# A change to a kernel

A Trainium2 kernel in raw Bass. Each change is traced through the code before it is run; then its result is given, and at the end why.

## The inputs

From the reference program:

~~~python
D_MODEL = 1024
BATCH = 1
SEQ = 512
DEPTH = 1
HEAD_DIM = 64
MOBA_HEADS = 8
MOBA_BLOCK = 256
MOBA_TOPK = 3
SWA_Q_HEADS = 8
SWA_KV_HEADS = 2
SWA_WINDOW = 128
N_REL_BUCKETS = 32
REL_MAX_DISTANCE = 2048
D_FF = 4 * D_MODEL
Q_CHUNK = 128
NORM_EPS = 1e-6
MOBA_WIDTH = MOBA_HEADS * HEAD_DIM
SWA_Q_WIDTH = SWA_Q_HEADS * HEAD_DIM
SWA_KV_WIDTH = SWA_KV_HEADS * HEAD_DIM
N_ATTN_HEADS = MOBA_HEADS + SWA_Q_HEADS
IN_WIDTH = 3 * MOBA_WIDTH + SWA_Q_WIDTH + 2 * SWA_KV_WIDTH + 2 * D_MODEL
kernel_name = "hybrid_moba_swa_gated_block"
_drawn_inputs = setup_inputs
def setup_inputs(seed: int = 0) -> dict:
    key = jax.random.key(seed)
    ks = jax.random.split(key, 20)
    f32 = jnp.float32
    nrm = lambda k, shape, s: jax.random.normal(k, shape, f32) * s
    return {
        "x": nrm(ks[0], (BATCH, SEQ, D_MODEL), 1.0),
        "rel_bias": nrm(ks[1], (N_REL_BUCKETS, N_ATTN_HEADS), 0.5),
        "g_mix": 1.0 + nrm(ks[2], (DEPTH, D_MODEL), 0.02),
        "w_in": nrm(ks[3], (DEPTH, D_MODEL, IN_WIDTH), D_MODEL ** -0.5),
        "b_gate": nrm(ks[4], (DEPTH, 2 * D_MODEL), 0.02),
        "q_norm_a": 1.0 + nrm(ks[5], (DEPTH, HEAD_DIM), 0.02),
        "k_norm_a": 1.0 + nrm(ks[6], (DEPTH, HEAD_DIM), 0.02),
        "q_norm_b": 1.0 + nrm(ks[7], (DEPTH, HEAD_DIM), 0.02),
        "k_norm_b": 1.0 + nrm(ks[8], (DEPTH, HEAD_DIM), 0.02),
        "sinks": nrm(ks[9], (DEPTH, SWA_Q_HEADS), 0.5),
        "w_branch_a": nrm(ks[10], (DEPTH, MOBA_WIDTH, D_MODEL), MOBA_WIDTH ** -0.5),
        "w_branch_b": nrm(ks[11], (DEPTH, SWA_Q_WIDTH, D_MODEL), SWA_Q_WIDTH ** -0.5),
        "w_out": nrm(ks[12], (DEPTH, D_MODEL, D_MODEL), D_MODEL ** -0.5),
        "g_ffn": 1.0 + nrm(ks[13], (DEPTH, D_MODEL), 0.02),
        "w_ff1": nrm(ks[14], (DEPTH, D_MODEL, D_FF), D_MODEL ** -0.5),
        "w_ff2": nrm(ks[15], (DEPTH, D_FF, D_MODEL), D_FF ** -0.5),
    }
def setup_inputs(seed=0):
    import zlib
    import numpy as np
    out = dict(_drawn_inputs(seed))
    spreads = {}
    factors = {'g_mix': 8.0,
     'b_gate': 8.0,
     'q_norm_a': 8.0,
     'k_norm_a': 8.0,
     'q_norm_b': 8.0,
     'k_norm_b': 8.0,
     'sinks': 29.841,
     'g_ffn': 8.669}
    for name, (base, spread) in spreads.items():
        noise = np.random.default_rng([zlib.crc32(name.encode()), seed]).standard_normal(out[name].shape)
        drawn = base * np.exp(spread * noise) if base else spread * noise
        out[name] = __import__('jax').numpy.asarray(drawn.astype(out[name].dtype))
    for name, factor in factors.items():
        out[name] = (out[name] * factor).astype(out[name].dtype)
    return out
~~~

## The kernel

This version passes the check below. Parts that the changes do not touch are left out, as marked.

~~~python
import numpy as np
import concourse.bass as bass
from concourse import mybir
from contextlib import ExitStack
D, S, HD, DFF = 1024, 512, 64, 4096
P = 128
KT = D // P
QT = S // P
NBUCKET, MAXDIST, WINDOW = 32, 2048, 128
EPS = 1e-6
MASK = -1e30
NH = 16
N_QKV, N_GATE, N_BRANCH, N_OUT = 18, 16, 8, 8
G_GATE = N_QKV
G_BRANCH = G_GATE + N_GATE
G_OUT = G_BRANCH + N_BRANCH
G_FF = G_OUT + N_OUT
CHUNKS, TILES = 8, 4
N_FF = CHUNKS * TILES
G_DOWN = G_FF + N_FF
N_SLABS = G_DOWN + N_FF
# ... lines 22 to 27 stand in the diff
QKV_KIND = ["va"] * N_VA + ["k", "q", "q", "q", "q"] + ["k", "q"] * 4 + ["v"]
QKV_TILE = [None] * N_VA + [0, 1, 2, 3, 4] + [5, 9, 6, 10, 7, 11, 8, 12] + [0]
FIRST_A = 9
Y_B, Y_A = 1, 9
C_MIX, C_FFN, C_BGATE, C_NORM, C_SINK, N_PAR = 0, 8, 16, 32, 36, 44
T_A, T_B, N_TAB = 0, 640, 1024
B11, B12, B21, B22 = range(4)
PRODUCTS = 7
X_BANK, Z_BANK, Y_BANK = 0, 2, 4
BANK_OF = [X_BANK, Z_BANK, Y_BANK, X_BANK, Z_BANK, Y_BANK, Z_BANK]
READ_LAST = [3, 6, 5, 0, 1, 2, 4]
OPENS = (0, 1, 2)
SUM_OF = [None, 1, 3, 0, 3, 1, 2]
SLOT = [0, 1, 2, 3, 0, 1, 2]
FREED_BY = [4, 5, 6, 3, 0, 1, 2]
# ... lines 43 to 47 left out
LAST_T_UNITS, LAST_B_UNITS = (1, 6), (0, 2, 3, 4, 5)
STEPS = 4 * NH // 2
def norm_column(slab):
    return C_NORM + (0 if slab < FIRST_A else 2) + (QKV_KIND[slab] == "q")
def build(nc, x_t, slabs, params, table, onehot, tab_dram, out):
    F32, R = mybir.dt.float32, mybir.dt.float32r
    ALU, ACT = mybir.AluOpType, mybir.ActivationFunctionType
    ctx = ExitStack()
    with ctx:
        def sb(name, shape, dt):
            return ctx.enter_context(nc.sbuf_tensor(name, shape, dt))
        def two(name, shape):
            at = nc.sbuf_base
            first = sb(name, shape, R)
            return first, nc.alloc_sbuf_tensor_at(name + "_again", shape, F32, offset=at)
        def sem(name):
            return ctx.enter_context(nc.semaphore(name))
        w_raw = sb("w_raw", [P, RAW, D], F32)
        w_hi, w_lo = sb("w_hi", [P, WS, D], R), sb("w_lo", [P, WS, D], R)
        x_hi, x_hi_again = two("x_hi", [P, KT, S])
        x_lo, x_lo_again = two("x_lo", [P, KT, S])
        qk_hi, qk_hi_again = two("qk_hi", [P, 13, S])
        qk_lo, qk_lo_again = two("qk_lo", [P, 13, S])
        v_parts = sb("v_parts", [P, 5, D], R)
        vb_parts = v_parts[:, 0, :].rearrange("p (r a d) -> p r a d", r=QT, a=4)
        va_parts = v_parts[:, 1:5, :].rearrange("p j n -> p (j n)").rearrange(
            "p (r t a d) -> p r t a d", r=QT, t=4, a=4)
        va_hi_part = [va_parts[:, r, :, :, :].rearrange("p t a d -> p (t a) d")[:, 0::2, :] for r in range(QT)]
        va_lo_part = [va_parts[:, r, :, :, :].rearrange("p t a d -> p (t a) d")[:, 1::2, :] for r in range(QT)]
        store = sb("store", [P, 16, S], F32)
        pt_hi = sb("pt_hi", [P, QT, S], R)
        pt_lo, pt_lo_again = two("pt_lo", [P, QT, S])
        y_both = sb("y_both", [P, S], F32)
        probs = sb("probs", [P, 4, S], F32)
        bias_m = sb("bias_m", [P, 4, S], F32)
        r_all = sb("r_all", [P, S], F32)
        ident = sb("ident", [P, P], F32)
        ones = sb("ones", [P, 1], F32)
        head_ones = pt_lo[:, 1, 0:P]
        par = sb("par", [P, N_PAR], F32)
        softmax = sb("softmax", [P, 3, 8], F32)
# ... lines 89 to 120 left out
        slab_2, slab_3 = (G_FF + 2) % WS, (G_FF + 3) % WS
        last_from = unit_from[:6] + [raw_b[B11]]
        last_hi = [unit_hi[0], w_hi[:, slab_2, :], w_hi[:, slab_3, :], unit_hi[3], unit_hi[1], unit_hi[2], unit_hi[0]]
        last_lo = [unit_lo[0], w_lo[:, slab_2, :], w_lo[:, slab_3, :], unit_lo[3], unit_lo[1], unit_lo[2], unit_lo[0]]
        def w_slot(k, c):
            return last_hi[k] if isinstance(c, int) and c == CHUNKS - 1 and k in (1, 2) else None
        def unit_at(k, c):
            if isinstance(c, int) and c == CHUNKS - 1:
# ... lines 129 to 135 left out
        a11, a12, a21, a22 = u_block(0, 0), u_block(1, 0), u_block(0, 1), u_block(1, 1)
        s_2, s_3 = halves(x_lo_again[:, 7, :]), halves(x_hi_again[:, 7, :])
        s_4 = halves(y_both[:, :])
        u_from = [a11, s_2, a21, a12, s_3, s_4, a22]
        sums = [[store[:, 8 + 2 * (m + 2 * (j // 2)) + j % 2, :] for m in range(2)] for j in range(4)]
        common = [pt_lo_again[:, 2 + m, :] for m in range(2)]
        x1_rows = store[:, 8:16, :].rearrange("p (t a) n -> p t (a n)", a=2)
        ms2, r2 = softmax[:, 0, 0:QT], softmax[:, 1, 0:QT]
        arrived = [sem(f"slab_arrived{i}") for i in range(RAW)]
        x_arrived = [sem(f"x_arrived{i}") for i in range(KT)]
        par_arrived = sem("par_arrived")
        tab_arrived = sem("tab_arrived")
        tab_stored = sem("tab_stored")
        bias_arrived = [sem(f"bias_arrived{i}") for i in range(4)]
        out_stored = sem("out_stored")
# ... lines 151 to 156 stand in the diff
        xsq_ready, xsum_ready = sem("xsq_ready"), sem("xsum_ready")
        va_hi_ready, va_lo_ready = sem("va_hi_ready"), sem("va_lo_ready")
        r_col_ready = sem("r_col_ready")
        xsum_hi_ready, xsum_lo_ready = sem("xsum_hi_ready"), sem("xsum_lo_ready")
        first_arrived = [sem("first_arrived0"), sem("first_arrived1")]
        first_ready = sem("first_ready")
        rest_ready = sem("rest_ready")
        ms_done, ms_ready, r_root_ready, r_ready = (sem(n) for n in ("ms_done", "ms_ready", "r_root_ready", "r_ready"))
        tab_done, tab_copied = sem("tab_done"), sem("tab_copied")
        hot_ready, tabw_hi_ready, tabw_lo_ready = sem("hot_ready"), sem("tabw_hi_ready"), sem("tabw_lo_ready")
        pre_ready, pre_v_ready = sem("pre_ready"), sem("pre_v_ready")
        sq_ready, ss_done, ss_read = sem("sq_ready"), sem("ss_done"), sem("ss_read")
        sq_lo_ready = sem("sq_lo_ready")
        root_ready, fix_ready = sem("root_ready"), sem("fix_ready")
# ... lines 171 to 176 left out
        pv_done, y_part_ready, y_sum_ready = sem("pv_done"), sem("y_part_ready"), sem("y_sum_ready")
        y_hi_ready, y_lo_ready = sem("y_hi_ready"), sem("y_lo_ready")
        gate_ready = sem("gate_ready")
        part_ready, m_ready = sem("part_ready"), sem("m_ready")
        m_hi_ready, m_lo_ready = sem("m_hi_ready"), sem("m_lo_ready")
        x2_arrived = [sem(f"x2_arrived{i}") for i in range(KT)]
        x1_hi_ready, x1_lo_ready = sem("x1_hi_ready"), sem("x1_lo_ready")
        x1t_done, x1_rows_ready = sem("x1t_done"), sem("x1_rows_ready")
        ms2_ready, r2_ready = sem("ms2_ready"), sem("r2_ready")
        relu_ready, u_ready, s_ready = sem("relu_ready"), sem("u_ready"), sem("s_ready")
        u_hi_ready, u_lo_ready = sem("u_hi_ready"), sem("u_lo_ready")
        b_arrived = [sem(f"b_arrived{i}") for i in range(4)]
        t_ready, t_lo_ready, b_lo_ready = sem("t_ready"), sem("t_lo_ready"), sem("b_lo_ready")
        unit_hi_ready = sem("unit_hi_ready")
# ... lines 191 to 196 stand in the diff
            return sum(kind == "v" for kind in QKV_KIND[:slab])
        def read(g):
            return g - N_QKV + 1
        def acc(g):
            return bank[(0, 1, 2, 6, 7)[g % 5]]
        def is_v(g):
            return QKV_KIND[g] == "v"
        N_QK, N_V = qk_count(N_QKV), v_count(N_QKV)
        LAST_Q, LAST_V = N_QKV - 2, N_QKV - 1
        def ss_bank(n):
            return bank[3 + n % 2] if n < N_QK - 1 else acc(LAST_Q - 2)
        def va_tile(r):
            return acc(r)[:, :].rearrange("p (h d) -> p h d", h=2 * N_VA)
        def key_tiles(i, qt):
# ... lines 211 to 262 left out
        def unit_count(k, c):
            order = LAST_UNITS if isinstance(c, int) and c == CHUNKS - 1 else range(PRODUCTS)
# ... lines 265 to 269 left out
        def freed_count(k, c):
            by = (LAST_FREED_BY if isinstance(c, int) and c == CHUNKS - 1 else FREED_BY)[k]
# ... lines 272 to 274 left out
        def tokens(j, m):
            return m + 2 * (j // 2)
        HALVES = [slice(0, S // 2), slice(S // 2, S)]
        def factor(j, m):
            t = tokens(j, m)
            return r2[:, t:t + 1]
        def load_first(engine, g):
            engine.dma_start(w_raw[:, g, 0:FIRST * P], slabs[g][:, 0:FIRST * P]).then_inc(first_arrived[g], 16)
        def load_rest(engine, g):
            engine.dma_start(w_raw[:, g, FIRST * P:D], slabs[g][:, FIRST * P:D]).then_inc(arrived[g], 16)
        block = ctx.enter_context(nc.Block())
        @block.sync
        def _(sp):
            def load_slab(g):
                if g >= RAW:
# ... lines 290 to 295 stand in the diff
            def load_bias(i):
                if i >= 4:
                    sp.wait_ge(max_ready, 8 * (i // 2 - 1))
                else:
                    sp.wait_ge(tab_stored, 16)
                at, n = (T_B, 2 * P) if i < 8 else (T_A, S)
                src = bass.AP(tensor=tab_dram.tensor, offset=i * N_TAB + at, ap=[[1, P], [1, n]])
                sp.dma_start(bias_m[:, i % 4, 0:n], src).then_inc(bias_arrived[i % 4], 16)
            sp.dma_start(par[:, :], params).then_inc(par_arrived, 16)
            for k in range(KT):
                if k == 4:
                    load_first(sp, 1)
                    load_rest(sp, 1)
                sp.dma_start(store[:, k, :], x_t[k]).then_inc(x_arrived[k], 16)
            sp.dma_start(hot, onehot).then_inc(tab_arrived, 16)
            sp.dma_start(tabw[0:NBUCKET, :], table).then_inc(tab_arrived, 16)
            def load_down(b, src):
                sp.dma_start(raw_b[b], src).then_inc(b_arrived[b], 16)
            def slab_of(c, g):
                if isinstance(c, int):
                    return slabs[c * TILES + g]
                at = sp.snap(c * TILES + g)
                return slabs[bass.ds(at, 1)].rearrange("a p n -> (a p) n")
            for g in range(2, G_FF + AHEAD):
                if g == 16:
                    sp.wait_ge(tab_copied, 2)
                    sp.dma_start(tab_dram, tab).then_inc(tab_stored, 16)
                if g == 17:
                    for i in range(4):
                        load_bias(i)
                if g >= G_GATE + 7 and (g - G_GATE - 3) % 2 == 0 and g - G_GATE - 3 < NH:
                    load_bias(g - G_GATE - 3)
                    load_bias(g - G_GATE - 2)
                if G_BRANCH + 6 <= g < G_OUT + 6:
                    n = g - G_BRANCH - 6
                    sp.wait_ge(acc_read, read(G_BRANCH + n))
                    sp.dma_start(store[:, n, :], x_t[n]).then_inc(x2_arrived[n], 16)
                if G_OUT + 5 <= g < G_OUT + 9:
                    if g == G_OUT + 5:
                        sp.wait_ge(max_ready, 2 * STEPS)
                        sp.wait_ge(slab_done, G_OUT)
                    b = (B11, B12, B22, B21)[g - G_OUT - 5]
                    load_down(b, slabs[G_DOWN + b])
# ... lines 339 to 345 stand in the diff
                sp.wait_ge(done, count)
                load_down(b, src)
            def loads(c, ups):
                for j in ups:
                    load_up(j, c)
                reload(B11, product_done, product_count(2, 1, c), c)
                reload(B12, product_done, product_count(4, 1, c), c)
                reload(B22, b_lo_ready, c * 3 + 3, c)
                reload(B21, t_lo_ready, c * 4 + 4, c)
            with sp.Fori(0, CHUNKS - 2) as c:
                loads(c, range(AHEAD, AHEAD + TILES))
            loads(CHUNKS - 2, [AHEAD])
            def store_part(count, j, m, part):
                sp.wait_ge(out_ready, count)
                at = slice(S * (j % 2) + part.start, S * (j % 2) + part.stop)
                sp.dma_start(out[tokens(j, m)][:, at], sums[j][m][:, part]).then_inc(out_stored, 16)
# ... lines 362 to 365 left out
            sp.wait_ge(out_stored, 16 * 9)
        @block.gpsimd
        def _(pool):
# ... lines 369 to 373 left out
            pool.wait_ge(w_hi_ready, 1)
            pool.tensor_scalar(w_hi[:, 0, FIRST * P:D], w_raw[:, 0, FIRST * P:D], 1.0, 0.0,
                               ALU.mult, ALU.add).then_inc(w_hi_ready, 1)
            def split_lo(g, count):
                pool.wait_ge(w_hi_ready, count)
                pool.tensor_tensor(w_lo[:, g % WS, :], w_raw[:, g % RAW, :],
                                   w_hi[:, g % WS, :].bitcast(F32), ALU.subtract).then_inc(w_lo_ready, 1)
            def qk_split_lo(g):
                t, n = QKV_TILE[g], qk_count(g)
                pool.wait_ge(qk_hi_ready, n + 1)
                pool.tensor_tensor(qk_lo[:, t, :], pre[n % 2], qk_hi[:, t, :].bitcast(F32),
                                   ALU.subtract).then_inc(qk_lo_ready, 1)
# ... lines 386 to 391 left out
            def y_lo(p):
                pool.wait_ge(y_hi_ready, p + 1)
                pool.tensor_tensor(qk_lo[:, y_tile(p), :], y_both[:, :], qk_hi[:, y_tile(p), :].bitcast(F32),
                                   ALU.subtract).then_inc(y_lo_ready, 1)
            pool.wait_ge(w_lo_ready, 3)
            for s in range(4, G_GATE + 2):
                split_lo(s, s + 3)
                if s - 4 >= N_VA:
                    qk_split_lo(s - 4)
            for step in range(STEPS + 1):
                if step >= 1:
                    normalise(step - 1)
                if step == 4:
                    qk_split_lo(LAST_Q)
                if step >= 3 and step % 2:
                    s = G_GATE + 2 + (step - 3) // 2
                    split_lo(s, s + 3)
                if step >= 8 and step % 4 == 0:
                    y_lo(step // 4 - 2)
            split_lo(G_BRANCH + 1, G_BRANCH + 4)
            split_lo(LATE + 1, LATE + 4)
# ... lines 413 to 419 stand in the diff
                pool.tensor_tensor(low, from_, high.bitcast(F32), ALU.subtract).then_inc(b_lo_ready, 1)
            def chunk_lows(c):
                down_lo(0, c)
                up_lo(3, c)
                up_lo(4, c)
                down_lo(3, c)
                up_lo(5, c)
                up_lo(6, c)
                down_lo(5, c)
            def last_lows(c):
                down_lo(0, c)
                up_lo(3, c)
                pool.wait_ge(s_ready, c * 4 + 4)
                down_lo(2, c)
                pool.wait_ge(u_lo_ready, u_count(2, c))
                down_lo(3, c)
# ... lines 436 to 442 stand in the diff
        def _(act):
            def split_hi(g, c=0):
                act.wait_ge(arrived[g % RAW], 16 * (g // RAW + 1) + c * (16 * TILES // RAW))
                if g >= WS:
                    act.wait_ge(slab_done, c * TILES + (g - WS + 1))
                act.activation(w_hi[:, g % WS, :], w_raw[:, g % RAW, :], ACT.Copy).then_inc(w_hi_ready, 1)
            def hi_part(g, part, loaded):
                act.wait_ge(loaded, 16)
                act.activation(w_hi[:, g, part], w_raw[:, g, part], ACT.Copy).then_inc(w_hi_ready, 1)
            load_first(act, 0)
            act.preload_act_table_set("natural_log_exp_and_others")
            load_rest(act, 0)
            act.wait_ge(par_arrived, 16)
            for k in range(KT):
                if k == 0:
                    hi_part(0, slice(0, FIRST * P), first_arrived[0])
                if k == 4:
                    act.wait_ge(w_hi_ready, 2)
                    hi_part(1, slice(0, FIRST * P), first_arrived[1])
                    hi_part(1, slice(FIRST * P, D), arrived[1])
                act.wait_ge(x_arrived[k], 16)
                act.activation(x_hi[:, k, :], store[:, k, :], ACT.Copy,
                               scale=par[:, C_MIX + k:C_MIX + k + 1]).then_inc(x_hi_ready, 1)
# ... lines 466 to 477 left out
            def power(out_, square, in_, ready, count):
                act.activation(out_, in_, ACT.Ln).then_inc(ready, 1)
                act.wait_ge(ready, count - 2)
                act.activation(out_, out_, ACT.Exp, scale=-0.5).then_inc(ready, 1)
                act.wait_ge(ready, count - 1)
                act.activation(square, out_, ACT.Square).then_inc(ready, 1)
            def qkv_hi(g):
# ... lines 485 to 488 left out
                act.activation(qk_hi[:, t, :], pre[n % 2], ACT.Copy).then_inc(qk_hi_ready, 1)
            def v_hi(g):
                act.wait_ge(vt_done, v_count(g) + 1)
                act.activation(vb_parts[:, :, 0::2, :],
                               bank[5][:, :].rearrange("p (t e d) -> p t e d", t=QT, e=2),
                               ACT.Copy).then_inc(v_hi_ready, 1)
# ... lines 495 to 500 left out
            def va_hi(r):
                act.wait_ge(slab_done, N_VA)
                act.wait_ge(r_col_ready, QT)
                act.activation(va_hi_part[r], va_tile(r), ACT.Copy,
                               scale=r_col[:, r:r + 1]).then_inc(va_hi_ready, 1)
# ... lines 506 to 512 left out
            def table_hi():
                act.wait_ge(tab_arrived, 32)
                act.wait_ge(const_ready, 3)
                act.activation(tabw_hi, tabw, ACT.Copy).then_inc(tabw_hi_ready, 1)
                for h in range(2):
                    act.activation(hot_r[h], hot[:, S * h:S * h + S], ACT.Copy).then_inc(hot_ready, 1)
# ... lines 519 to 528 left out
            def exps(step):
                for u, i, e, qt in units(step):
                    n = P * key_tiles(i, qt)[1]
                    if i < 8:
                        if u >= 4:
                            act.wait_ge(pt_done, u - 3)
                        act.activation(probs[:, u % 4, n:n + 1], par[:, C_SINK + i:C_SINK + i + 1],
                                       ACT.Copy).then_inc(sink_ready, 1)
# ... lines 537 to 539 left out
                    act.activation(probs[:, u % 4, 0:n], probs[:, u % 4, 0:n], ACT.Exp, scale=-1.0,
                                   bias=neg[:, u % 8:u % 8 + 1],
                                   accum_out=den[:, u % 8:u % 8 + 1]).then_inc(exp_ready, 1)
            def probs_t_hi(step):
                for u, i, e, qt in units(step):
                    keys = key_columns(i, qt)
                    act.wait_ge(pt_done, u + 1)
                    act.activation(pt_hi[:, slot(u), keys], bank[5 + e][:, keys], ACT.Copy).then_inc(pt_hi_ready, 1)
# ... lines 548 to 552 left out
            def y_parts(p):
                for i in (2 * p, 2 * p + 1):
# ... lines 555 to 557 left out
                    act.activation(y_part(i), y_bank(i % 2)[HD:P, :], ACT.Copy).then_inc(y_part_ready, 1)
            def y_hi(p):
                act.wait_ge(y_sum_ready, 2 * p + 2)
                act.activation(qk_hi[:, y_tile(p), :], y_both[:, :], ACT.Copy).then_inc(y_hi_ready, 1)
# ... lines 562 to 584 left out
            for n in range(N_BRANCH):
# ... lines 586 to 589 left out
                act.activation(x_hi[:, n, :], tmp_a, ACT.Copy).then_inc(m_hi_ready, 1)
            def x1_rows_copy(n):
                act.wait_ge(x1t_done, n + 1)
                act.activation(x1_rows[:, :, P * n:P * n + P], bank[n % 5][:, :].rearrange("p (t n) -> p t n", t=QT),
                               ACT.Copy).then_inc(x1_rows_ready, 1)
            for n in range(N_OUT):
                split_hi(G_OUT + n + 2)
                act.wait_ge(acc_read, read(G_OUT + n))
                act.activation(qk_hi[:, n, :], store[:, n, :], ACT.Copy,
                               scale=par[:, C_FFN + n:C_FFN + n + 1]).then_inc(x1_hi_ready, 1)
                if n:
                    x1_rows_copy(n - 1)
            def relu(j, c):
                act.wait_ge(slab_done, c * TILES + (G_FF + j + 1))
                act.activation(u_raw[:, j % TILES, :], bank[7 - j % 2][:, :], ACT.Relu).then_inc(relu_ready, 1)
            def square(j, c):
                act.wait_ge(relu_ready, c * TILES + (j + 1))
                u = u_raw[:, j % TILES, :]
                act.activation(u, u, ACT.Square).then_inc(u_ready, 1)
            def down_hi(k, c):
                from_, high, _ = unit_at(k, c)
                if k in T_UNITS:
                    act.wait_ge(t_ready, c * 4 + {1: 2, 2: 1, 4: 3, 6: 4}[k])
                else:
                    act.wait_ge(b_arrived[{0: B11, 3: B21, 5: B22}[k]], c * 16 + 16)
                if high is w_slot(k, c):
                    act.wait_ge(slab_done, c * TILES + (G_FF + k + 2))
                else:
                    act.wait_ge(product_done, freed_count(k, c))
                act.activation(high, from_, ACT.Copy).then_inc(unit_hi_ready, 1)
            def u_part_hi(k, c):
                if k in (1, 2, 4, 5):
                    act.wait_ge(s_ready, c * 4 + {4: 1, 2: 2, 1: 3, 5: 4}[k])
# ... lines 623 to 628 stand in the diff
            def chunk(c, first=False):
                down_hi(0, c)
                down_hi(1, c)
# ... lines 632 to 637 stand in the diff
                    mean_squares(0)
                    mean_squares(1)
# ... lines 640 to 645 stand in the diff
                if first:
                    mean_squares(2)
                    mean_squares(3)
                relu(3, c)
                square(3, c)
# ... lines 651 to 657 stand in the diff
                square(4, c)
                down_hi(5, c)
                down_hi(6, c)
            def last_chunk(c):
# ... lines 662 to 667 stand in the diff
                square(2, c)
                u_part_hi(0, c)
                down_hi(1, c)
                u_part_hi(4, c)
                relu(3, c)
                square(3, c)
                down_hi(2, c)
                for k in (1, 2, 3):
                    u_part_hi(k, c)
                down_hi(4, c)
                u_part_hi(5, c)
                down_hi(5, c)
                u_part_hi(6, c)
                down_hi(6, c)
            relu(0, 0)
            split_hi(G_FF + 2)
            square(0, 0)
            x1_rows_copy(KT - 1)
            chunk(0, first=True)
            with act.Fori(1, CHUNKS - 1) as c:
                chunk(c)
            last_chunk(CHUNKS - 1)
        @block.vector
        def _(dve):
            dve.memset(ones[:, :], 1.0 / D).then_inc(const_ready, 1)
# ... lines 693 to 696 left out
            dve.memset(mean_ones.bitcast(F32), 1.0 / D)
# ... lines 698 to 705 left out
            def split_first(g):
                part = slice(0, FIRST * P)
                dve.wait_ge(w_hi_ready, 2 * g + 1)
                dve.tensor_tensor(w_lo[:, g, part], w_raw[:, g, part], w_hi[:, g, part].bitcast(F32),
                                  ALU.subtract).then_inc(first_ready, 1)
            def split_rest(g):
                part = slice(FIRST * P, D)
                dve.wait_ge(w_hi_ready, 2 * g + 2)
                dve.tensor_tensor(w_lo[:, g, part], w_raw[:, g, part], w_hi[:, g, part].bitcast(F32),
                                  ALU.subtract).then_inc(rest_ready, 1)
            for k in range(KT):
# ... lines 717 to 724 left out
                dve.scalar_tensor_tensor(out=x_lo[:, k, :], in0=store[:, k, :],
                                         scalar=par[:, C_MIX + k:C_MIX + k + 1],
                                         in1=x_hi[:, k, :].bitcast(F32), op0=ALU.mult,
                                         op1=ALU.subtract).then_inc(x_lo_ready, 1)
            def split_lo(g, lots):
                dve.wait_ge(w_hi_ready, g + 3)
                dve.tensor_tensor(w_lo[:, g % WS, :], w_raw[:, g % RAW, :],
                                  w_hi[:, g % WS, :].bitcast(F32), ALU.subtract).then_inc(w_lo_ready, lots)
            split_lo(2, 2)
            for k in range(1, KT):
                if k == KT - 2:
                    split_lo(3, 1)
# ... lines 737 to 739 left out
                if k == KT - 1:
                    dve.tensor_tensor(x_sum_hi, x_sum, xsq[k % 4], ALU.add).then_inc(xsum_hi_ready, 1)
                dve.tensor_tensor(x_sum, x_sum, xsq[k % 4], ALU.add).then_inc(xsum_ready, 1)
            dve.wait_ge(xsum_hi_ready, 1)
            dve.wait_ge(xsum_ready, KT - 1)
            dve.tensor_tensor(x_sum_lo, x_sum, x_sum_hi.bitcast(F32), ALU.subtract).then_inc(xsum_lo_ready, 1)
            def refine(out_, root_, square, x, ready, count):
# ... lines 747 to 749 left out
                dve.scalar_tensor_tensor(out=out_, in0=out_, scalar=1.5, in1=root_, op0=ALU.add,
                                         op1=ALU.mult).then_inc(ready, 1)
            def qk_split_squares(g):
# ... lines 753 to 756 left out
                dve.tensor_tensor(sq_lo[n % 2], sq[n % 2], sq_hi[n % 2].bitcast(F32),
                                  ALU.subtract).then_inc(sq_lo_ready, 1)
            def x_mean_square():
                dve.wait_ge(ms_done, 1)
                dve.tensor_scalar(r_inv_sq, bank[5][:, :], EPS, None, ALU.add).then_inc(ms_ready, 1)
# ... lines 762 to 766 left out
                for r in range(QT):
                    if r:
                        dve.wait_ge(r_col_ready, r)
                    dve.tensor_tensor_reduce(out=diagonal, in0=r_all[:, P * r:P * r + P], in1=ident[:, :], scale=1.0,
                                             scalar=0.0, op0=ALU.mult, op1=ALU.add,
                                             accum_out=r_col[:, r:r + 1]).then_inc(r_col_ready, 1)
            def va_lo(r):
                dve.wait_ge(va_hi_ready, r + 1)
                dve.scalar_tensor_tensor(out=va_lo_part[r], in0=va_tile(r), scalar=r_col[:, r:r + 1],
                                         in1=va_hi_part[r].bitcast(F32), op0=ALU.mult,
                                         op1=ALU.subtract).then_inc(va_lo_ready, 1)
            def qk_mean(g):
# ... lines 779 to 782 left out
                dve.scalar_tensor_tensor(out=mean_sq[n % 2], in0=r_inv_sq, scalar=EPS, in1=ss_bank(n)[:, :],
                                         op0=ALU.mult, op1=ALU.add).then_inc(ss_read, 1)
# ... lines 785 to 805 left out
            def v_split_lo(g):
                t = QKV_TILE[g]
                dve.wait_ge(v_hi_ready, v_count(g) + 1)
                dve.tensor_tensor(vb_parts[:, :, 1::2, :],
                                  bank[5][:, :].rearrange("p (t e d) -> p t e d", t=QT, e=2),
                                  vb_parts[:, :, 0::2, :].bitcast(F32),
                                  ALU.subtract).then_inc(v_lo_ready, 1)
# ... lines 813 to 818 left out
            for g in range(N_VA, N_QKV):
                if g in (10, 11):
                    table_half(g - 10)
                if g == 8:
                    dve.wait_ge(tabw_hi_ready, 1)
                    dve.tensor_tensor(tabw_lo, tabw, tabw_hi.bitcast(F32), ALU.subtract).then_inc(tabw_lo_ready, 1)
# ... lines 825 to 832 left out
            def scores_max(u, i, e, qt):
# ... lines 834 to 840 left out
                dve.tensor_tensor_reduce(
                    out=probs[:, u % 4, 0:n], in0=scores_at(step, e), in1=bias_m[:, i % 4, bias_columns(i, n)],
                    scale=-1.0, scalar=par[:, C_SINK + i:C_SINK + i + 1] if i < 8 else 3e38,
                    op0=ALU.add, op1=ALU.min, accum_out=neg[:, u % 8:u % 8 + 1]).then_inc(max_ready, 1)
# ... lines 845 to 848 left out
            def probs_t_lo(u, i, e, qt):
                keys = key_columns(i, qt)
                dve.wait_ge(pt_hi_ready, u + 1)
                dve.tensor_tensor(pt_lo[:, slot(u), keys], bank[5 + e][:, keys], pt_hi[:, slot(u), keys].bitcast(F32),
                                  ALU.subtract).then_inc(pt_lo_ready, 1)
# ... lines 854 to 857 left out
            def y_sums(p):
                for i in (2 * p, 2 * p + 1):
# ... lines 860 to 862 left out
                    dve.tensor_tensor(y_both[HEADS[i % 2], ::-1], y_bank(i % 2)[0:HD, :], y_part(i),
                                      ALU.add).then_inc(y_sum_ready, 1)
            def y_lo(p):
                dve.wait_ge(y_hi_ready, p + 1)
                dve.tensor_tensor(qk_lo[:, y_tile(p), :], y_both[:, :], qk_hi[:, y_tile(p), :].bitcast(F32),
                                  ALU.subtract).then_inc(y_lo_ready, 1)
# ... lines 869 to 887 left out
            for n in range(N_BRANCH):
# ... lines 889 to 897 left out
                if g + 2 == LATE:
                    dve.wait_ge(w_hi_ready, LATE + 3)
                    dve.wait_ge(w_lo_ready, LATE - 1)
                    dve.tensor_tensor(w_lo[:, LATE % WS, :], w_raw[:, LATE % RAW, :],
                                      w_hi[:, LATE % WS, :].bitcast(F32), ALU.subtract).then_inc(w_lo_ready, 1)
                dve.wait_ge(part_ready, n + 1)
                dve.wait_ge(acc_read, read(g))
                dve.tensor_tensor(tmp_a, tmp_a, tmp_b, ALU.add).then_inc(m_ready, 1)
                dve.wait_ge(m_hi_ready, n + 1)
                dve.tensor_tensor(x_lo[:, n, :], tmp_a, x_hi[:, n, :].bitcast(F32),
                                  ALU.subtract).then_inc(m_lo_ready, 1)
            for n in range(N_OUT):
# ... lines 910 to 912 left out
                dve.tensor_tensor(store[:, n, :], bank[5 + n % 2][:, :], store[:, n, :],
                                  ALU.add).then_inc(acc_read, 1)
                dve.wait_ge(x1_hi_ready, n + 1)
                dve.scalar_tensor_tensor(out=qk_lo[:, n, :], in0=store[:, n, :],
                                         scalar=par[:, C_FFN + n:C_FFN + n + 1],
                                         in1=qk_hi[:, n, :].bitcast(F32), op0=ALU.mult,
                                         op1=ALU.subtract).then_inc(x1_lo_ready, 1)
            def weight_sum_1(c):
                dve.wait_ge(b_arrived[B11], c * 16 + 16)
                dve.wait_ge(b_arrived[B12], c * 16 + 16)
                dve.tensor_tensor(t_1, raw_b[B12], raw_b[B11], ALU.subtract).then_inc(t_ready, 1)
            def weight_sum_2(c):
                dve.wait_ge(b_arrived[B22], c * 16 + 16)
                dve.wait_ge(t_ready, c * 4 + 1)
                dve.tensor_tensor(t_2, raw_b[B22], t_1, ALU.subtract).then_inc(t_ready, 1)
            def weight_sum_3(c):
                dve.tensor_tensor(raw_b[B12], raw_b[B22], raw_b[B12], ALU.subtract).then_inc(t_ready, 1)
            def weight_sum_4(c):
                dve.wait_ge(b_arrived[B21], c * 16 + 16)
                dve.tensor_tensor(t_2, raw_b[B21], t_2, ALU.subtract).then_inc(t_ready, 1)
# ... lines 933 to 939 left out
            def down_lo(k, c):
                from_, high, low = unit_at(k, c)
                dve.wait_ge(unit_hi_ready, unit_count(k, c))
                dve.tensor_tensor(low, from_, high.bitcast(F32), ALU.subtract).then_inc(t_lo_ready, 1)
            def u_part_lo(k, c):
                dve.wait_ge(u_hi_ready, u_count(k, c))
                dve.tensor_tensor(halves(x_lo[:, k, :]), u_from[k], halves(x_hi[:, k, :]).bitcast(F32),
                                  ALU.subtract).then_inc(u_lo_ready, 1)
            def u_sums_even(c):
                dve.wait_ge(u_ready, c * TILES + 3)
                dve.tensor_tensor(s_3, a11, a21, ALU.subtract).then_inc(s_ready, 1)
                u_part_lo(0, c)
                u_part_lo(4, c)
            def u_sums_odd(c):
                dve.wait_ge(u_ready, c * TILES + 4)
                dve.tensor_tensor(a21, a21, a22, ALU.add).then_inc(s_ready, 1)
                dve.wait_ge(s_ready, c * 4 + 2)
                dve.tensor_tensor(s_2, a21, a11, ALU.subtract).then_inc(s_ready, 1)
                dve.wait_ge(s_ready, c * 4 + 3)
                dve.tensor_tensor(s_4, a12, s_2, ALU.subtract).then_inc(s_ready, 1)
# ... lines 960 to 963 left out
            def scaled(j, m, product, ready):
                to = sums[j][m]
                dve.scalar_tensor_tensor(out=to, in0=product, scalar=factor(j, m), in1=to,
                                         op0=ALU.mult, op1=ALU.add).then_inc(ready, 1)
            def add_product(k, m, c):
# ... lines 969 to 972 left out
                if k == 0:
                    dve.tensor_tensor(common[m], out_, common[m], ALU.add).then_inc(sum_read, 1)
# ... lines 975 to 989 left out
            dve.tensor_scalar(r2, ms2, 1.0 / D, EPS, ALU.mult, ALU.add).then_inc(r2_ready, 1)
# ... lines 991 to 994 left out
            with dve.Fori(1, CHUNKS - 2) as c:
# ... lines 996 to 999 left out
            b, c = CHUNKS - 2, CHUNKS - 1
# ... lines 1001 to 1016 left out
            dve.tensor_tensor(last_from[6], raw_b[B21], t_2, ALU.subtract).then_inc(t_ready, 1)
# ... lines 1018 to 1048 left out
            dve.scalar_tensor_tensor(out=to[:, part], in0=bank[Z_BANK + 1][:, part], scalar=factor(2, 1),
                                     in1=to[:, part], op0=ALU.mult, op1=ALU.add).then_inc(rest_sum_ready, 1)
# ... lines 1051 to 1055 left out
            for h, part in enumerate(HALVES):
# ... lines 1057 to 1061 left out
                dve.scalar_tensor_tensor(out=to[:, part], in0=product[:, part], scalar=factor(2, 1), in1=to[:, part],
                                         op0=ALU.mult, op1=ALU.add).then_inc(out_ready, 1)
        @block.tensor
        def _(pe):
# ... lines 1066 to 1073 left out
            def weight(g, kt):
                c = slice(P * kt, P * kt + P)
                return w_hi[:, g % WS, c], w_lo[:, g % WS, c]
# ... lines 1077 to 1103 left out
            def qkv_read(g):
                if g < N_VA:
                    pe.wait_ge(va_lo_ready, g + 1)
                elif is_v(g):
# ... lines 1108 to 1132 left out
            def va_weight(kt):
                g, at = kt // 2, slice(S * (kt % 2), S * (kt % 2) + S)
                return w_hi[:, g % WS, at], w_lo[:, g % WS, at]
            def va_product(kt, r, n):
# ... lines 1137 to 1139 left out
                elif n == 1:
                    if kt % 2 == 0 and kt < 4:
                        pe.wait_ge(first_ready, kt // 2 + 1)
                    elif kt < 4:
# ... lines 1144 to 1149 left out
            for kt in range(KT):
                if kt < 4:
                    pe.wait_ge(w_hi_ready, kt + 1)
                else:
                    pe.wait_ge(w_lo_ready, kt // 2)
# ... lines 1155 to 1166 left out
            for g in range(N_VA, N_QKV):
                pe.wait_ge(w_lo_ready, g)
# ... lines 1169 to 1226 left out
            def gate_part(j, kts, stop):
                g = G_GATE + j
                if kts[0] == 0:
                    pe.wait_ge(w_lo_ready, g)
# ... lines 1231 to 1258 left out
            def branch_b(n, kts=(0, 1, 2, 3)):
                g = G_BRANCH + n
                if kts[0] == 0:
                    pe.wait_ge(w_lo_ready, g)
                    if n == 0:
                        pe.wait_ge(acc_read, read(g - 1))
                    elif n == 1:
# ... lines 1266 to 1290 left out
            def out_part(n, kts):
                g = G_OUT + n
                if kts[0] == 0:
                    pe.wait_ge(w_lo_ready, g)
# ... lines 1295 to 1303 left out
                pe.wait_ge(acc_read, read(G_OUT + n))
                if n >= 5:
                    pe.wait_ge(x1_rows_ready, n - 4)
                for t in range(QT):
                    last = pe.transpose(bank[n % 5][:, P * t:P * t + P], store[:, n, P * t:P * t + P], ident[:, :])
                    if (n, t) == (N_OUT - 2, 0):
                        last.then_inc(product_done, 2 * PRODUCTS)
                last.then_inc(x1t_done, 1)
            out_part(0, range(KT - 1))
            out_part(1, [0, 1])
            out_part(0, [KT - 1])
            out_part(1, range(2, KT))
            x1_transpose(0)
            for n in range(2, N_OUT):
                out_part(n, range(KT))
# ... lines 1319 to 1325 stand in the diff
            def product_part(k, m, out_, high, low, cols, opens):
                to = out_[:, cols]
                for p in range(2):
                    at = slice(S // 2 * p + P * m, S // 2 * p + P * m + P)
                    u_high, u_low = x_hi[:, k, at], x_lo[:, k, at]
                    pe.matmul(to, u_high, high[:, p, cols], start=(opens and p == 0), stop=False,
                              skip_group_check=True)
                    pe.matmul(to, u_high, low[:, p, cols], start=False, stop=False, skip_group_check=True)
                    last = pe.matmul(to, u_low, high[:, p, cols], start=False, stop=(p == 1), skip_group_check=True)
                return last
            def product(k, c, final=False):
                by_dve, by_pool = (LAST_T_UNITS, LAST_B_UNITS) if final else (T_UNITS, B_UNITS)
                if k in by_dve:
                    pe.wait_ge(t_lo_ready, c * len(T_UNITS) + (by_dve.index(k) + 1))
                else:
# ... lines 1341 to 1345 left out
                for m in range(2):
                    back = READ_LAST[k]
                    if final and k == 6:
                        pe.wait_ge(out_ready, 3 + m)
                    else:
                        pe.wait_ge(sum_read, product_count(back, m, c) - (2 * PRODUCTS if back >= k else 0))
                    out_ = bank[BANK_OF[k] + m]
                    if final and (k, m) == (6, 1):
                        product_part(k, m, out_, high, low, HALVES[0], False).then_inc(half_done, 1)
                        product_part(k, m, bank[LAST_HALF], high, low, HALVES[1], True).then_inc(product_done, 1)
                    else:
                        product_part(k, m, out_, high, low, slice(0, S), k in OPENS).then_inc(product_done, 1)
            pe.wait_ge(w_lo_ready, G_FF)
            for kt in range(KT):
                pe.wait_ge(x1_lo_ready, kt + 1)
# ... lines 1361 to 1371 stand in the diff
            for k in range(5):
                product(k, b)
            for j in range(1, TILES):
                up(j, c)
            for k in (5, 6):
                product(k, b)
            for k in range(PRODUCTS):
                product(k, c, True)
def rel_bucket(n):
    n = np.maximum(n, 0)
    exact = NBUCKET // 2
    nf = np.maximum(n, 1).astype(np.float32)
    large = exact + (np.log(nf / np.float32(exact)) / np.float32(np.log(MAXDIST / exact))
                     * np.float32(NBUCKET - exact)).astype(np.int32)
    return np.where(n < exact, n, np.minimum(large, NBUCKET - 1))
# ... lines 1387 to 1393 left out
def as_slabs(w):
    n = w.shape[1] // P
    return w.reshape(KT, P, n, P).transpose(2, 1, 0, 3).reshape(n, P, D)
def kernel(**inputs):
# ... lines 1398 to 1403 left out
    at = np.cumsum([0, wa, wa, wa, wa, 2 * HD, 2 * HD, D])
    qa, ka, va, qb, kb, vb, ga, gb = (w_in[:, i:j] for i, j in zip(at, [*at[1:], w_in.shape[1]]))
    qb = qb.reshape(D, 8, HD)[:, order_b].reshape(D, wa)
    ka, qa = ka.reshape(D, 4, P), qa.reshape(D, 4, P)
    kq = [t[:, p] for p in range(4) for t in (ka, qa)]
    va_slabs = va.reshape(KT // 2, 2, P, S).transpose(0, 2, 1, 3).reshape(KT // 2, P, D)
    w_qkv = np.concatenate([kb, qb, *kq, vb, ga, gb], axis=1)
    branch_b = a["w_branch_b"][0].reshape(8, HD, D)[order_b].reshape(wa, D)
    w_branch = np.concatenate([branch_b, a["w_branch_a"][0]], axis=0)
    half = D // 2
    down = a["w_ff2"][0].reshape(CHUNKS, 2, 2, P, 2, half).transpose(0, 2, 4, 3, 1, 5).reshape(N_FF, P, D)
# ... lines 1415 to 1425 left out
    arrays = {
        "x_t": a["x"].reshape(S, D).T.reshape(KT, P, S),
# ... lines 1428 to 1434 left out
    out = nc.dram_tensor("out", (QT, P, D), F32, kind="ExternalOutput").ap()
    build(nc, *aps, tab_dram, out)
    r = run_bass_kernel_spmd(nc, [arrays], core_ids=[0])
    return r.results[0]["out"].reshape(1, S, D)
~~~

## The check

Each version is built for the chip and then run in the instruction-level simulator with its race detector on. The run must end, and the outputs must be finite and agree with the reference within bounds. A version can fail by a data race, a semaphore race, a deadlock, NaN or inf, wrong values, a read of memory that it has not written, or a refusal by the build. The simulator fills memory that was never written with NaN and refuses most reads of bytes that still belong to an earlier tile.

## Change 1, to the kernel above

~~~diff
--- before.py
+++ after.py
@@ -22,6 +22,7 @@
 LATE = G_BRANCH + 2
 AHEAD = 7
 RAW, WS = 4, 2
+CHUNK_SLOTS = TILES // WS
 FIRST = 4
 WARM_UP = 10
 N_VA = 4
@@ -151,6 +152,8 @@
         const_ready, ident_ready = sem("const_ready"), sem("ident_ready")
         par_ready = sem("par_ready")
         w_hi_ready, w_lo_ready = sem("w_hi_ready"), sem("w_lo_ready")
+        w_minus_ready = sem("w_minus_ready")
+        w_lo_added = [sem(f"w_lo_added{i}") for i in range(WS)]
         slab_done = sem("slab_done")
         acc_read = sem("acc_read")
         x_hi_ready, x_lo_ready = sem("x_hi_ready"), sem("x_lo_ready")
@@ -191,6 +194,8 @@
         product_done, sum_read = sem("product_done"), sem("sum_read")
         rest_sum_ready, half_done = sem("rest_sum_ready"), sem("half_done")
         out_ready = sem("out_ready")
+        def lo_added(j, c):
+            return 16 * (CHUNK_SLOTS * c + (j - 1) // WS)
         def qk_count(slab):
             return sum(kind in "qk" for kind in QKV_KIND[:slab])
         def v_count(slab):
@@ -290,6 +295,8 @@
                     if g < RAW + 2:
                         sp.wait_ge(first_ready, g - RAW + 1)
                         sp.wait_ge(rest_ready, g - RAW + 1)
+                    elif g - RAW > G_FF + WS:
+                        sp.wait_ge(w_lo_added[(g - RAW) % WS], lo_added(g - RAW - G_FF, 0))
                     else:
                         sp.wait_ge(w_lo_ready, g - RAW)
                 sp.dma_start(w_raw[:, g % RAW, :], slabs[g]).then_inc(arrived[g % RAW], 16)
@@ -339,7 +346,7 @@
                 load_slab(g)
             def load_up(j, c):
                 src = slab_of(c, G_FF + j)
-                sp.wait_ge(w_lo_ready, c * TILES + (G_FF + j - RAW))
+                sp.wait_ge(w_lo_added[(G_FF + j - RAW) % WS], lo_added(j - RAW, c))
                 sp.dma_start(w_raw[:, (G_FF + j) % RAW, :], src).then_inc(arrived[(G_FF + j) % RAW], 16)
             def reload(b, done, count, c):
                 src = slab_of(c, G_DOWN + TILES + b)
@@ -413,7 +420,10 @@
             for g in range(LATE + 2, G_FF + 3):
                 split_lo(g, g + 3)
             def up_lo(j, c):
-                split_lo(G_FF + j, c * TILES + (G_FF + j + 3))
+                g = G_FF + j
+                pool.wait_ge(w_minus_ready, c * TILES + (j - 2))
+                pool.dma_start(w_lo[:, g % WS, :].bitcast(F32), w_raw[:, g % RAW, :],
+                               accum_op=ALU.add).then_inc(w_lo_added[g % WS], 16)
             def down_lo(k, c):
                 from_, high, low = unit_at(k, c)
                 pool.wait_ge(unit_hi_ready, unit_count(k, c))
@@ -436,7 +446,7 @@
                 down_lo(4, c)
                 pool.wait_ge(u_lo_ready, u_count(3, c))
                 down_lo(5, c)
-            with pool.Fori(0, CHUNKS - 1) as c:
+            for c in range(CHUNKS - 1):
                 chunk_lows(c)
             last_lows(CHUNKS - 1)
         @block.scalar
@@ -623,6 +633,10 @@
                 else:
                     act.wait_ge(u_ready, c * TILES + (3 if k == 0 else 4))
                 act.activation(halves(x_hi[:, k, :]), u_from[k], ACT.Copy).then_inc(u_hi_ready, 1)
+            def split_minus(j, c):
+                g = G_FF + j
+                act.activation(w_lo[:, g % WS, :], w_raw[:, g % RAW, :], ACT.Copy,
+                               scale=-1.0).then_inc(w_minus_ready, 1)
             def mean_squares(t):
                 act.activation(flat(store[:, 2 * t:2 * t + 2, :]), x1_rows[:, t, :], ACT.Square,
                                accum_out=ms2[:, t:t + 1]).then_inc(ms2_ready, 1)
@@ -632,6 +646,7 @@
                 down_hi(2, c)
                 relu(1, c)
                 split_hi(G_FF + 3, c)
+                split_minus(3, c)
                 square(1, c)
                 if first:
                     act.wait_ge(x1_rows_ready, KT)
@@ -640,6 +655,7 @@
                 down_hi(3, c)
                 relu(2, c)
                 split_hi(G_FF + 4, c)
+                split_minus(4, c)
                 square(2, c)
                 u_part_hi(0, c)
                 u_part_hi(4, c)
@@ -651,7 +667,9 @@
                 for k in U_ORDER[2:]:
                     u_part_hi(k, c)
                 split_hi(G_FF + 5, c)
+                split_minus(5, c)
                 split_hi(G_FF + 6, c)
+                split_minus(6, c)
                 down_hi(4, c)
                 act.wait_ge(u_lo_ready, c * PRODUCTS + PRODUCTS)
                 relu(4, c)
@@ -662,6 +680,7 @@
                 down_hi(0, c)
                 relu(1, c)
                 split_hi(G_FF + 3, c)
+                split_minus(3, c)
                 square(1, c)
                 down_hi(3, c)
                 relu(2, c)
@@ -1319,7 +1338,10 @@
                 x1_transpose(n - 1)
             def up(j, c):
                 g = G_FF + j
-                pe.wait_ge(w_lo_ready, c * TILES + g)
+                if isinstance(c, int) and c == 0 and j <= WS:
+                    pe.wait_ge(w_lo_ready, g)
+                else:
+                    pe.wait_ge(w_lo_added[g % WS], lo_added(j, c))
                 if j >= 2:
                     pe.wait_ge(relu_ready, c * TILES + (j - 1))
                 slab_part(g, bank[7 - j % 2], from_qk, range(KT)).then_inc(slab_done, 1)
@@ -1361,11 +1383,14 @@
                 last = slab_part(G_FF, bank[7], from_qk, [kt], kt == 0, kt == KT - 1)
             last.then_inc(slab_done, 1)
             x1_transpose(N_OUT - 1)
-            with pe.Fori(0, CHUNKS - 2) as c:
+            def chunk(c):
                 for j in range(1, TILES + 1):
                     up(j, c)
                 for k in range(PRODUCTS):
                     product(k, c)
+            chunk(0)
+            with pe.Fori(1, CHUNKS - 2) as c:
+                chunk(c)
             b, c = CHUNKS - 2, CHUNKS - 1
             for j in range(1, TILES + 1):
                 up(j, b)
~~~

### Trace

1. The hunks, in order.
- Constant `CHUNK_SLOTS = TILES // WS` = 2.
- Semaphores `w_minus_ready` and `w_lo_added[0..1]`.
- `lo_added(j, c)` = 16*(2c + (j-1)//2).
- `load_slab`: a new branch for `g - RAW > G_FF + WS`.
- `load_up`: waits on `w_lo_added` in place of `w_lo_ready`.
- Pool `up_lo`: a subtract becomes an accumulating DMA from `w_raw` into `w_lo`; its loop is unrolled in Python.
- ScalarE `split_minus`: writes the negated slab into `w_lo`; it is called after `split_hi` for j = 3..6 in `chunk` and j = 3 in `last_chunk`.
- TensorE `up`: a new wait; chunk 0 is peeled from the loop.

2. Constants: G_FF = 18+16+8+8 = 50, WS = 2, RAW = 4, AHEAD = 7, CHUNKS = 8. Slab G_FF+j lies in w slot j%2 and raw slot (50+j)%4. Three semaphores are added. The printed lists, counted roughly, stay well below the 256 the Trainium skill gives. No buffer grows.

3. Values. ScalarE writes `w_lo` with `scale=-1.0` into dtype R, so the bytes are the negative of the rounded slab, that is -w_hi, since rounding to nearest is symmetric. The DMA then adds `w_raw` in F32: w_raw - w_hi, the former low part. The old Pool subtract stored through R; the DMA stores through `.bitcast(F32)`. Does the missing rounding matter? The residue is what the rounding removed, so it needs few bits, and the error of any further rounding inside the multiply is a second-order one. The values hold.

4. Is the DMA legal? It is issued from Pool, and the Trainium skill's DMA page ties accumulation to SWDGE. Both sides are F32, [128, 1024], one 4 KiB run per partition, with partitions on dim 0 and no repeated element. Could a builder check on float32r operands object to an F32 writer? The code already fills `mean_ones` with `dve.memset(mean_ones.bitcast(F32), 1.0 / D)`, an F32 view of what appears to be an R operand. The Trainium skill does not say whether such a check treats a DMA otherwise; that remains a residual risk without a printed refusal.

5. Counts for `w_minus_ready`. Act raises it in the order 3, 4, 5, 6. Pool awaits c*4 + (j-2): chunk 0 gives 1, 2, 3, 4; chunk 3 gives 13..16; chunk 7 has only j = 3, awaiting 29. Act raises 7*4 = 28 in chunks 0..6 (one call plus `Fori(1, 7)`), then one in `last_chunk`: 29. They meet.

6. Counts for `w_lo_added`. Slot 1 gets j = 3 and 5, slot 0 gets j = 4 and 6, so each slot rises 32 per chunk. `lo_added(3,0)` = 16, `(4,0)` = 16, `(5,0)` = 32, `(6,0)` = 32. `up(1,1)` awaits 32 on slot 1, which is chunk 0's j = 5, the same slab. `up(2,1)` awaits 32 on slot 0, j = 6. In the middle, `up(3,3)` awaits 16*7 = 112 on slot 1: three full chunks (96) plus one. At the end `up(1,7)` awaits 224 and `up(3,7)` 240; chunks 0..6 give 224, and the last DMA makes 240.

7. Chunk 0's j = 1 and 2 use `w_lo_ready` 51 and 52. Pool's loop `range(LATE + 2, G_FF + 3)` ends with slab 52, so 52 is reached. `up(3,0)` and `up(4,0)` take the new semaphore. Peeling is necessary for this choice, and `isinstance(c, int) and c == 0` sees it.

8. Loads. `load_slab` runs to g = 56, where g - RAW = 52, not above 52; the new branch never runs there, and the old wait of 52 is met. `load_up(7,c)` awaits j = 3 on slot (53)%2 = 1 at 16*(2c+1); `load_up(10,c)` awaits j = 6 on slot 0 at 32(c+1). The final load is `loads(6, [7])`, awaiting 208 on slot 1: 6*32 + 16 = 208. The raw bytes are therefore overwritten only once the accumulating DMA has read them.

9. ScalarE also reads those raw bytes twice. Is that closed for the reload? The DMA starts after `pool.wait_ge(w_minus_ready, ...)`, which fires at completion of `split_minus`; `split_hi` precedes it on ScalarE, whose queue the skill calls strict FIFO. In-order completion there is the same assumption that the cumulative `w_hi_ready` counts make. The same chain replaces the dropped Pool wait on `w_hi_ready` for TensorE's read of `w_hi`.

10. WAR on `w_lo`. `split_minus(3, c)` writes slot 1, last read by j = 1. The preceding `split_hi` executes `act.wait_ge(slab_done, c * TILES + (g - WS + 1))`: for g = 53, c = 0 this is 52, slabs 0..51 finished, including G_FF+1. For j = 6 it is 55, so j = 4 has been consumed. `split_hi` also awaited `arrived`, so the data is in place for both copies.

11. Accumulate hazard. The skill warns that nothing may touch the destination between an accumulate's read and write. The earlier write of -w_hi is complete by `w_minus_ready`; TensorE reads only after the full 16 per DMA; the next `split_minus` on that slot follows `slab_done`. Can two DMAs on one semaphore be in flight together, letting partial increments satisfy a wait? j = 5 needs `slab_done` for j = 3, and `up(3)` waited for that DMA's full count. Slots have separate semaphores, so j = 3 and j = 4 may overlap harmlessly.

12. Last chunk reuse. `last_lo[1]` and `last_lo[2]` are `w_lo` slots 0 and 1. `down_hi` awaits `slab_done` of j = 2 and j = 3 there, and the low writers await `unit_hi_ready`; j = 3's DMA ended before its matmuls. Ordered.

13. Deadlock. Pool's order is unchanged and each wait moves from `split_hi` to the immediately following `split_minus`. `split_minus` has no waits. Act's `split_hi(5)` needs `up(3)`, which needs the j = 3 DMA, issued before Pool's next wait. `relu(4)` follows the j = 4 chain in the same way. No cycle.

14. Peeled and unrolled loops. Pool with c = 0..6 and TensorE with c = 0 never equal CHUNKS-1, so the special branches in `unit_at` and `w_slot` stay off. The bodies of `product_count` and `unit_count` are omitted. `lo_added` multiplies an integer by a loop value on its right, an expression form whose support the printed lines do not show.

15. Weighing: no printed line leaves an access unordered or a count unmet. The riskiest access is the DMA's read-modify-write of `w_lo`, closed by `pool.wait_ge(w_minus_ready, c * TILES + (j - 2))` before it and `pe.wait_ge(w_lo_added[g % WS], lo_added(j, c))` after it. The residual risk is a build refusal over the F32 DMA write into an R operand. A pass is forecast.

Verdict before the run: it passes the check (chance of passing: 70 in 100).

### Result

The version passed the check. It also gave the right result on a Trainium2 chip.

## Why change 1 passed

A near version read memory that it had not written, or went out of bounds:

~~~text
RuntimeError: Attempt to read data for sbuf tensor w_lo_again_49 (id: 9) accessed memory that's potentially conflicting with
  - w_lo (line 59, 
~~~

From that version to this one (the hunks that bear on the fault; 5 others are left out):

~~~diff
--- before.py
+++ after.py
@@ -65,6 +65,5 @@
             return ctx.enter_context(nc.semaphore(name))
         w_raw = sb("w_raw", [P, RAW, D], F32)
-        w_hi = sb("w_hi", [P, WS, D], R)
-        w_lo, w_lo_again = two("w_lo", [P, WS, D])
+        w_hi, w_lo = sb("w_hi", [P, WS, D], R), sb("w_lo", [P, WS, D], R)
         x_hi, x_hi_again = two("x_hi", [P, KT, S])
         x_lo, x_lo_again = two("x_lo", [P, KT, S])
@@ -419,14 +418,10 @@
             split_lo(G_BRANCH + 1, G_BRANCH + 4)
             split_lo(LATE + 1, LATE + 4)
-            for g in range(LATE + 2, G_FF + 1):
+            for g in range(LATE + 2, G_FF + 3):
                 split_lo(g, g + 3)
-            for g in (G_FF + 1, G_FF + 2):
-                pool.wait_ge(w_hi_ready, g + 3)
-                pool.tensor_tensor(w_lo[:, g % WS, :], w_raw[:, g % RAW, :],
-                                   w_hi[:, g % WS, :].bitcast(F32), ALU.subtract).then_inc(w_lo_added[g % WS], 16)
             def up_lo(j, c):
                 g = G_FF + j
                 pool.wait_ge(w_minus_ready, c * TILES + (j - 2))
-                pool.dma_start(w_lo_again[:, g % WS, :], w_raw[:, g % RAW, :],
+                pool.dma_start(w_lo[:, g % WS, :].bitcast(F32), w_raw[:, g % RAW, :],
                                accum_op=ALU.add).then_inc(w_lo_added[g % WS], 16)
             def down_lo(k, c):
~~~

The accumulating DMA is the one new access that both reads and writes its destination: the Trainium skill's DMA page says an accumulate "reads its destination and writes it later". Those bytes, minus the rounded slab, are put there by `act.activation(w_lo[:, g % WS, :], ...)` in `split_minus`. The read must therefore find them under the name that wrote them.

`pool.dma_start(w_lo[:, g % WS, :].bitcast(F32), ...)` does so. It is another dtype view of the one tensor `w_lo`, and both sides of the DMA are F32.

The near version declared `w_lo, w_lo_again = two("w_lo", [P, WS, D])`, a second tensor at the same offset, and gave the DMA `w_lo_again` as destination. The message reports a read of `w_lo_again_49` that potentially conflicts with `w_lo`. The likely read is the first accumulate, j = 3 in chunk 0. The rule on names comes from the message.

The kernel's other aliases are safe where printed: `s_2` in `x_lo_again` is written by `dve.tensor_tensor(s_2, ...)` and read through `u_from` under that same name.

Order is kept by `pool.wait_ge(w_minus_ready, c * TILES + (j - 2))` before the DMA, and for TensorE by `lo_added` after it.

The trace in hindsight. The forecast was right. Steps 10 and 11 decided the ordering: `slab_done` 52 covers slabs 0 to 51, and each DMA on a slot is complete before the next one there. Recounted, `w_minus_ready` reaches 28 + 1 = 29 and the last `load_up` awaits 6*32 + 16 = 208.

The trace closed order and dtype but never asked under which tensor name the accumulate reads its destination, which is where the near version broke. Step 4 rested on left-out lines for `mean_ones`, and step 3 assumed symmetric rounding. The result settles the doubts of steps 4 and 14: the build took the F32 view of an R tensor and the loop-value product, and the values agreed, on the chip too.

To carry over. When a compute write is replaced by an accumulating DMA, treat its destination as a read and check that the bytes were last written under that same tensor name: here a bitcast of the tensor passes, while a second tensor placed over the same bytes was refused.
